# A change to a kernel

A Trainium2 kernel in raw Bass. Each change is traced through the code before it is run; then its result is given, and at the end why.

## The inputs

From the reference program:

~~~python
D_MODEL = 1024
BATCH = 1
SEQ = 128
DEPTH = 2
DEC_BATCH = 1
DEC_SEQ = 128
PAST_LEN = 128
GRID_W = 64
N_EVEN = (DEPTH + 1) // 2
N_ODD = DEPTH // 2
MLA_HEADS = 8
QK_NOPE = 64
QK_ROPE = 32
QK_HEAD = QK_NOPE + QK_ROPE
V_HEAD = 64
Q_LORA = 256
KV_LORA = 128
ROPE_THETA = 10000.0
MLA_WIDTH = MLA_HEADS * V_HEAD
SC_GROUPS = 8
SC_WIDTH = D_MODEL // 2
SC_KERNEL = 3
IN0_WIDTH = Q_LORA + KV_LORA + QK_ROPE + 3 * SC_WIDTH
IN0_SPLITS = (Q_LORA, Q_LORA + KV_LORA, Q_LORA + KV_LORA + QK_ROPE,
              Q_LORA + KV_LORA + QK_ROPE + SC_WIDTH, Q_LORA + KV_LORA + QK_ROPE + 2 * SC_WIDTH)
CONF_KERNEL = 31
D_FF = 2816
N_EXPERTS = 8
TOP_K = 2
D_FF_EXPERT = 3584
Q_BLOCK = 128
EPS = 1e-6
kernel_name = "hybrid_mla_shortconv_conformer_moe_dit_step"
~~~

The reference program's inputs, by name, type and shape:

~~~text
x_prompt: float32 [1, 128, 1024]
x_sample: float32 [1, 128, 1024]
cache_ckv: float32 [1, 1, 128, 128]
cache_kpe: float32 [1, 1, 128, 32]
c: float32 [1, 1024]
c_ctx: float32 [1024]
ada_w: float32 [2, 1024, 6144]
ada_b: float32 [2, 6144]
norm_mix: float32 [2, 1024]
norm_ffn: float32 [2, 1024]
w_in: float32 [1, 1024, 1952]
q_a_norm: float32 [1, 256]
w_qb: float32 [1, 256, 768]
kv_a_norm: float32 [1, 128]
w_kvb: float32 [1, 128, 1024]
q_norm: float32 [1, 96]
k_norm: float32 [1, 96]
w_sc: float32 [1, 3, 512]
w_o: float32 [1, 1024, 1024]
ffn_gu: float32 [1, 1024, 5632]
ffn_down: float32 [1, 2816, 1024]
conv_pw1: float32 [1, 1024, 2048]
conv_pw1_b: float32 [1, 2048]
conv_dw: float32 [1, 31, 1024]
conv_dw_b: float32 [1, 1024]
conv_ln_g: float32 [1, 1024]
conv_ln_b: float32 [1, 1024]
conv_pw2: float32 [1, 1024, 1024]
conv_pw2_b: float32 [1, 1024]
router: float32 [1, 1024, 8]
moe_gu: float32 [1, 8, 1024, 7168]
moe_down: float32 [1, 8, 3584, 1024]
~~~

## The kernel

This version passes the check below. Parts that the changes do not touch are left out, as marked.

~~~python
import concourse.bass as bass
from concourse import mybir
from contextlib import ExitStack
F32 = mybir.dt.float32
F32R = mybir.dt.float32r
I32 = mybir.dt.int32
ALU = mybir.AluOpType
ACT = mybir.ActivationFunctionType
AX = mybir.AxisListType.X
P = 128
D = 1024
KT = D // P
KH = KT // 2
TILES = 2
HEADS, NOPE, ROPE, VH = 8, 64, 32, 64
QK = NOPE + ROPE
# ... lines 17 to 21 left out
D_FF, D_FFE, EXPERTS = 2816, 3584, 8
UNIT = 256
UC = UNIT // P
EPS = 1e-6
SCALE = float(QK) ** -0.5
# ... lines 27 to 31 left out
C_ID, C_BEFORE, C_ONES, C_IOTA = 0, P, 2 * P, 3 * P
# ... lines 33 to 36 left out
C_END = C_SUMB + 2 * P
# ... lines 38 to 56 left out
def plan():
# ... lines 58 to 76 left out
    order.extend([("wo", h, kh) for h in (0, 1) for kh in (0, 1)])
# ... lines 78 to 82 left out
    order.extend([("pw2", h, kh) for h in (0, 1) for kh in (0, 1)])
# ... lines 84 to 86 left out
STREAM = {p: n for n, p in enumerate(ORDER)}
DIRECT = [p for p in ORDER if p[0] == "ada"]
SPLIT = [p for p in ORDER if p[0] != "ada"]
NUM = {p: n for n, p in enumerate(SPLIT)}
DNUM = {p: n for n, p in enumerate(DIRECT)}
N_DENSE = len(ORDER)
N_SPLIT = len(SPLIT)
UNITS_E = D_FFE // UNIT
STREAM_E = ffn_stream(UNITS_E)
NUM_E = {p: n for n, p in enumerate(STREAM_E)}
# ... lines 97 to 102 stand in the diff
def build(nc, t, outs):
    ctx = ExitStack()
    with ctx:
        def sb(name, shape, dt=F32, where=None):
            return (where or ctx).enter_context(nc.sbuf_tensor(name, shape, dt))
        ring = ExitStack()
        raw = sb("raw", [P, RAWS, PIECE], where=ring)
# ... lines 110 to 114 left out
        hidH = sb("hidH", [P, KT, TILES * P], F32R)
        hidL = sb("hidL", [P, KT, TILES * P], F32R)
        gate = sb("gate", [P, TILES, D])
        ph = ExitStack()
        upH = sb("upH", [P, 2, UC, TILES * P], F32R, where=ph)
        upL = sb("upL", [P, 2, UC, TILES * P], F32R, where=ph)
        ph.close()
        ph = ExitStack()
        vTpad = sb("vTpad", [P, SCC, TILES, P + 2], where=ph)
        ph.close()
        sb("up_space", [P, 4 * UC * TILES * P])
        const = sb("const", [P, C_END])
# ... lines 127 to 134 left out
        router_w = sb("router_w", [P, KT, EXPERTS])
        ph = ExitStack()
        z0 = sb("z0", [P, TILES, Z0], where=ph)
        kv_lat = sb("kv_lat", [P, 3, KV_LORA], where=ph)
        kpe_c = sb("kpe_c", [P, ROPE], where=ph)
        kv_gain = sb("kv_gain", [P, KV_LORA], where=ph)
        q_gain = sb("q_gain", [P, QK], where=ph)
        k_gain = sb("k_gain", [P, QK], where=ph)
        vals = sb("vals", [P, 3, HEADS, VH], where=ph)
        qT = sb("qT", [QK, TILES, HEADS, P], where=ph)
        kT = sb("kT", [QK, 3, HEADS, P], where=ph)
        work = sb("work", [P, 3 * HEADS * P], where=ph)
        ph.close()
        ph = ExitStack()
        act = sb("act", [P, 2, TILES, UNIT], where=ph)
        ph.close()
        ph = ExitStack()
        ag = sb("ag", [P, 2, TILES, 512], where=ph)
        uT = sb("uT", [P, KT, TILES, P + 2 * PAD], where=ph)
        sg = sb("sg", [P, UC, TILES, P], where=ph)
        sq = sb("sq", [P, KT, TILES * P], where=ph)
        diag = sb("diag", [P, DIAGS, P], where=ph)
        stat = sb("stat", [P, 2, TILES * P], where=ph)
        pw2_b = sb("pw2_b", [1, D], where=ph)
        ph.close()
# ... lines 160 to 176 stand in the diff
        bank = ctx.enter_context(nc.psum_tensor("bank", [P, 8, 512], F32))
        ident = const[:, C_ID:C_ID + P]
        hid4 = hid[:, :, :].rearrange("p k (t n) -> p k t n", t=TILES)
        xhat = hid[:, :, :].rearrange("p k n -> p (k n)").rearrange("p (t d) -> p t d", t=TILES)
        stage = hid[:, :, :].rearrange("p k n -> p (k n)").rearrange("p (w t n) -> p w t n", w=2, t=TILES)
        gbT = gate[:, :, :].rearrange("p t d -> p (t d)")[:, 0:SCC * TILES * P].rearrange(
# ... lines 183 to 191 left out
        def S(name):
            if name not in sems:
                sems[name] = ctx.enter_context(nc.semaphore(name))
            return sems[name]
# ... lines 196 to 204 left out
        def cat(ap):
            return ap.rearrange("p a b -> p (a b)")
# ... lines 207 to 220 left out
        def width(piece):
# ... lines 222 to 225 left out
            if piece[0] == "win" and piece[1] == 0:
                return KH * Z0
            return PIECE
        def gu_parts(w_gu, ff, u, kh):
            v = w_gu.rearrange("(h k p) n -> h p k n", p=P, k=KH)[kh]
            return v[:, :, u * UNIT:(u + 1) * UNIT], v[:, :, ff + u * UNIT:ff + (u + 1) * UNIT]
        def col_part(w, kh, c0, cw):
            return w.rearrange("(h k p) n -> h p k n", p=P, k=KH)[kh][:, :, c0:c0 + cw]
# ... lines 234 to 237 left out
        def _(sp):
            def load(n, piece):
# ... lines 240 to 248 left out
                if kind in ("ffn", "pw1") and piece[1] != "d":
                    w, ff = (t["ffn_gu"][0], D_FF) if kind == "ffn" else (t["conv_pw1"][0], D)
                    dst = w_slot(raw, slot, (KH, 2, UNIT))
                    g, u = gu_parts(w, ff, piece[2], "ab".index(piece[1]))
                    sp.dma_start(dst[:, :, 0, :], g).then_inc(arrived, 16)
                    sp.dma_start(dst[:, :, 1, :], u).then_inc(arrived, 16)
                    return 32
                if kind == "ffn":
                    dst = w_slot(raw, slot, (UC, D))
                    src = t["ffn_down"][0].rearrange("(u c p) n -> u p c n", p=P, c=UC)[piece[2]]
                elif kind == "ada":
                    (l, c), kh = piece[1], piece[2]
                    dst = w_slot(raw, slot, (KH, 512))
                    src = col_part(t["ada_w"][l], kh, c * 512, 512)
                elif kind == "win":
                    c0, cw = W_CHUNK[piece[1]]
                    dst = w_slot(raw, slot, (KH, cw))
                    src = col_part(t["w_in"][0], piece[2], c0, cw)
                elif kind == "qb":
                    dst = w_slot(raw, slot, (2, HEADS * QK))
                    src = t["w_qb"][0].rearrange("(k p) n -> p k n", p=P)
                elif kind == "kvb":
                    dst = w_slot(raw, slot, (1, D))
                    src = t["w_kvb"][0].rearrange("(k p) n -> p k n", p=P)
                else:
                    w = t["w_o"][0] if kind == "wo" else t["conv_pw2"][0]
                    dst = w_slot(raw, slot, (KH, 512))
                    src = col_part(w, piece[2], piece[1] * 512, 512)
                sp.dma_start(dst, src).then_inc(arrived, 16)
# ... lines 278 to 280 left out
            def expert_load(e, first, i, free):
# ... lines 282 to 285 left out
                if kind == "d":
                    src = t["moe_down"][0].rearrange("e (u c p) n -> e u p c n", p=P, c=UC)
                    sp.dma_start(w_slot(raw, slot, (UC, D)), src[bass.ds(e, 1), u]).then_inc(arrived, 16)
                else:
                    kh = "ab".index(kind)
                    v = t["moe_gu"][0].rearrange("e (h k p) n -> e h p k n", p=P, k=KH)[bass.ds(e, 1), kh]
                    dst = w_slot(raw, slot, (KH, 2, UNIT))
                    c0 = u * UNIT
                    sp.dma_start(dst[:, :, 0, :], v[:, :, :, c0:c0 + UNIT]).then_inc(arrived, 16)
                    sp.dma_start(dst[:, :, 1, :], v[:, :, :, D_FFE + c0:D_FFE + c0 + UNIT]).then_inc(arrived, 16)
            def experts(passes):
# ... lines 297 to 308 left out
                with sp.Fori(1 if lead else 0, EXPERTS) as e:
                    for i in range(PER_E):
                        expert_load(e, first, i,
                                    lambda: sp.wait_ge(S("piece_used"), e * PER_E + (split + i - RAWS + 1)))
# ... lines 313 to 327 left out
        def expert_value(first, i):
# ... lines 329 to 331 left out
            passes = (first - N_DENSE) // (EXPERTS * PER_E)
            return slot_total(slot) + passes * EXPERTS * per + within, per
        @block.gpsimd
        def _(pool):
# ... lines 336 to 341 left out
            def gate_bias(i):
                l, c0 = i // 2, (2 if i % 2 == 0 else 5) * D
                src = t["ada_b"][l:l + 1, c0:c0 + D].partition_broadcast(P)
# ... lines 345 to 348 left out
                for tt in range(TILES):
                    pool.dma_start(gate[:, tt, :], src).then_inc(S("gate_bias"), 16)
# ... lines 351 to 366 left out
        def _(a):
            st = Steps(a)
            a.dma_start(const[:, :], t["table"]).then_inc(S("const_in"), 16)
# ... lines 370 to 379 left out
            for name, src in rows.items():
                a.dma_start(prow[ROWS[name]:ROWS[name] + src.shape[0], 0, :], src).then_inc(S("rows_in"), 16)
            a.dma_start(prow[0:96, 1, :], t["ada_b"].rearrange("l (r f) -> (l r) f", f=P)).then_inc(S("rows_in"), 16)
            for half in range(2):
                src = t["conv_dw"][0].rearrange("j (r f) -> (j r) f", f=P)[half * 124:(half + 1) * 124, :]
                a.dma_start(prow[0:124, 2 + half, :], src).then_inc(S("rows_in"), 16)
# ... lines 386 to 394 left out
            def high_part(n, w=PIECE):
# ... lines 396 to 399 left out
                a.activation(high[:, n % SPLITS, 0:w], raw[:, m % RAWS, 0:w], ACT.Copy).then_inc(S("high_ready"), 1)
# ... lines 401 to 457 left out
            def head_transposes_out(i):
                dst = qT[:, i] if i < 2 else kT[:, i - 2]
# ... lines 460 to 463 left out
            def values_out(i):
                b0 = (4, 0, 2)[i]
                a.wait_ge(S("heads_in"), 3 + i)
                src = cat(bank[:, b0:b0 + 2, :]).rearrange("p (h d) -> p h d", h=HEADS)[:, :, NOPE:]
# ... lines 468 to 524 left out
            for u in range(n_units):
# ... lines 526 to 534 left out
                for v in ([u - 1] if u >= 1 else []) + ([u] if u + 1 == n_units else []):
# ... lines 536 to 538 left out
                    src = bank[:, 6, :].rearrange("p (t c n) -> p c t n", t=TILES, c=UC)
                    st.mark(a.activation(upH[:, v % 2].rearrange("p c (t n) -> p c t n", t=TILES), src, ACT.Copy),
# ... lines 541 to 544 left out
            def glu_gate(u):
# ... lines 546 to 548 left out
                for c in range(UC):
                    k = u * UC + c
                    src = bank[:, 4:6, (UC + c) * P:(UC + c + 1) * P]
                    st.mark(a.activation(sg[:, c], src, ACT.Sigmoid,
# ... lines 553 to 562 left out
            for u in range(4):
# ... lines 564 to 568 left out
                for tt in range(TILES):
                    st.mark(a.activation(ag[:, u % 2, tt, :], bank[:, 2 * (u % 2) + tt, :], ACT.Copy), "ag_ready")
# ... lines 571 to 575 left out
            for k in range(DVE_TILES, KT):
                for j in range(TAPS):
# ... lines 578 to 580 left out
                    st.mark(a.activation(diag[:, i % DIAGS, :], ident, ACT.Copy,
# ... lines 582 to 598 left out
            for tt in range(TILES):
                st.mark(a.activation(hidH[:, :, tt * P:(tt + 1) * P], hid4[:, :, tt, :], ACT.Copy), "hid_high")
            named("pw2", 1, 1)
            def first_expert(kind, u):
# ... lines 603 to 606 left out
                a.activation(high[:, m % SPLITS, :], raw[:, n % RAWS, :], ACT.Copy).then_inc(S("high_ready"), 1)
# ... lines 608 to 611 left out
            first_expert("a", 1)
            for tt in range(TILES):
                a.wait_ge(S("tok_T"), tt + 1)
                st.mark(a.activation(tokH[:, tt, :], cat(bank[:, 2 * tt:2 * tt + 2, :]), ACT.Copy), "tok_high")
            a.wait_ge(S("top2_diff"), 1)
            st.mark(a.activation(small[:, 2:4], small[:, 0:2], ACT.Exp), "top2_exp")
# ... lines 618 to 632 stand in the diff
                    value, per = expert_value(first, i)
                    a.wait_ge(S(f"raw_in{n % RAWS}"), e * per + value)
                    a.wait_ge(S("piece_used"), e * PER_E + (m - SPLITS + 1))
                    a.activation(high[:, m % SPLITS, :], raw[:, n % RAWS, :], ACT.Copy).then_inc(S("high_ready"), 1)
                def silu(e, u):
                    a.wait_ge(S("piece_used"), e * PER_E + (split + NUM_E[("b", u)] + 1))
                    a.activation(eact[:, u % 2, :], bank[:, u % 2, 0:UNIT], ACT.Silu).then_inc(S("e_silu"), 1)
                def act_high(e, w):
                    a.wait_ge(S("e_T"), e * UNITS_E + (ge * UNITS_E + w + 1))
                    if w >= 2:
                        a.wait_ge(S("piece_used"), e * PER_E + (split + NUM_E[("d", w - 2)] + 1))
                    a.activation(upH[:, w % 2, :, 0:P], bank[:, 2 + w % 2, 0:UNIT].rearrange(
                        "p (c n) -> p c n", c=UC), ACT.Copy).then_inc(S("e_high"), 1)
                def parts(e, i0, i1, last=True):
                    for i in range(i0, i1):
                        if i < PER_E:
# ... lines 649 to 670 stand in the diff
                            S("out_high"), 1)
                    if not last:
                        parts(e, PER_E + LEAD - 1, PER_E + LEAD, last)
                        silu(e + 1, 0)
# ... lines 675 to 687 stand in the diff
            with a.If(most > 1):
                experts(N_DENSE + EXPERTS * PER_E, N_SPLIT + EXPERTS * PER_E, 1)
        @block.vector
        def _(v):
            st = Steps(v)
# ... lines 693 to 698 left out
            def mean_square(i):
                v.wait_ge(S("sum_sq"), 2 * i + 2)
                st.do(v.tensor_scalar(small[:, 0:2], small[:, 16:18], 1.0 / D, EPS, ALU.mult, ALU.add), "ms_ready")
# ... lines 702 to 706 left out
            def gain_scale(i):
# ... lines 708 to 710 left out
                st.do(v.scalar_tensor_tensor(aff[:, :, :], mod[:, l, 2 * w + 1], 1.0, g, ALU.add, ALU.mult),
                      "aff_ready")
            def modulate_context(i):
                l, w = i // 2, i % 2
                v.wait_ge(S("xhat_T"), i + 1)
                for k in range(KT):
                    st.mark(v.tensor_scalar(hid4[:, k, 0, :], bank[:, k // 4, (k % 4) * P:(k % 4 + 1) * P],
                                            aff[:, k, 0:1], mod[:, l, 2 * w, k, 0:1], ALU.mult, ALU.add),
                            "hid_ctx" if k == KT - 1 else "hid_parts")
            def hidden_low(high_count):
                for tt in range(TILES):
                    v.wait_ge(S("hid_high"), high_count + tt + 1)
                    st.mark(v.tensor_tensor(hidL[:, :, tt * P:(tt + 1) * P], hid4[:, :, tt, :],
                                            hidH[:, :, tt * P:(tt + 1) * P].bitcast(F32), ALU.subtract), "hid_low")
# ... lines 725 to 732 left out
            def mod_out(chunk, b):
                l, c = chunk
                v.wait_ge(S("ada_summed"), ada_n[0])
                dst = mod[:, l, {0: 0, 1: 1, 3: 2, 4: 3}[c // 2], (c % 2) * 4:(c % 2) * 4 + 4, :]
                bias = ada_bT[:, l * 48 + c * 4:l * 48 + c * 4 + 4].unsqueeze(2).to_broadcast([P, 4, 2])
                st.do(v.tensor_tensor(dst, bank[:, b, 0:8].rearrange("p (k c) -> p k c", c=2), bias, ALU.add),
                      "ada_out")
            def gate_out(chunk, b):
                c0 = (chunk[1] % 2) * 512
# ... lines 742 to 744 left out
                for tt in range(TILES):
                    dst = gate[:, tt, c0:c0 + 512]
                    st.do(v.tensor_tensor(dst, bank[:, b + tt, :], dst, ALU.add), "ada_out")
            def residual():
                for tt in range(TILES):
                    st.mark(v.tensor_tensor(xhat[:, tt, :], cat(bank[:, 2 + 2 * tt:4 + 2 * tt, :]), gate[:, tt, :],
                                            ALU.mult), "res_part")
                for tt in range(TILES):
                    v.wait_ge(S("res_part"), st.n["res_part"] - 1 + tt)
                    st.mark(v.tensor_tensor(x[:, tt, :], x[:, tt, :], xhat[:, tt, :], ALU.add), "residual")
# ... lines 755 to 761 left out
            for j, chunk in enumerate(ADA_FIRST):
# ... lines 763 to 809 left out
            def heads_in(i):
                dst = heads_raw[:, i % 2]
                if i >= 2:
                    v.wait_ge(S("heads_T"), 2 * (i - 1))
                if i < 2:
# ... lines 815 to 818 left out
                    src = bank[:, 2 * i:2 * i + 2, 0:4 * QK]
                    st.do(v.tensor_copy(dst.rearrange("p (a h) d -> p a (h d)", a=2), src), "heads_in")
                else:
# ... lines 822 to 827 left out
                    src = cat(bank[:, b0:b0 + 2, :]).rearrange("p (h d) -> p h d", h=HEADS)[:, :, 0:NOPE]
# ... lines 829 to 909 left out
            for c in range(SCC):
                for j in range(3):
                    w = par[:, ROWS["w_sc"] + j * SCC + c:ROWS["w_sc"] + j * SCC + c + 1]
                    src = vTpad[:, c, :, j:j + P]
                    dst = hid4[:, 4 + c, :, :]
# ... lines 915 to 953 left out
            for u in range(n_units):
# ... lines 955 to 967 left out
                for w in ([u - 1] if u >= 1 else []) + ([u] if u + 1 == n_units else []):
                    v.wait_ge(S("ffn_high"), w + 1)
                    src = bank[:, 6, :].rearrange("p (t c n) -> p c t n", t=TILES, c=UC)
# ... lines 971 to 995 left out
            def conv_taps(ks, j0, j1):
                for j in range(j0, j1):
                    for k in ks:
                        dst = hid4[:, k, :, :]
                        src = uT[:, k, :, j:j + P]
# ... lines 1001 to 1044 left out
            st.do(v.tensor_scalar(stat[:, 0, :], bank[:, 1, 0:TILES * P], 1.0 / D, EPS, ALU.mult, ALU.add), "ln_part")
# ... lines 1046 to 1072 left out
            iota8 = const[:, C_IOTA:C_IOTA + EXPERTS].unsqueeze(1).to_broadcast([P, TILES, EXPERTS])
            def wide(c0):
                return small[:, c0:c0 + TILES].unsqueeze(2).to_broadcast([P, TILES, EXPERTS])
            def first_of_max(logits, c_max, c_idx, out):
                st.do(v.tensor_reduce(small[:, c_max:c_max + TILES], r(logits), AX, ALU.max), "route_part")
                st.do(v.tensor_tensor(r(EQ), r(logits), wide(c_max), ALU.is_equal), "route_part")
                st.do(v.scalar_tensor_tensor(r(EQ), r(EQ), -float(EXPERTS), iota8, ALU.mult, ALU.add), "route_part")
                st.do(v.tensor_reduce(small[:, c_idx:c_idx + TILES], r(EQ), AX, ALU.min), "route_part")
                st.do(v.tensor_scalar(small[:, c_idx:c_idx + TILES], small[:, c_idx:c_idx + TILES],
                                      float(EXPERTS), None, ALU.add), "route_part")
                st.do(v.tensor_tensor(r(out), iota8, wide(c_idx), ALU.is_equal), "route_part")
            v.wait_ge(S("logits"), 1)
            st.do(v.tensor_copy(r(LG), bank[:, 6, 0:TILES * EXPERTS].rearrange("p (t e) -> p t e", t=TILES)),
                  "route_part")
            first_of_max(LG, 8, 12, MASK1)
            st.do(v.scalar_tensor_tensor(r(LG2), r(MASK1), -3.0e38, r(LG), ALU.mult, ALU.add), "route_part")
            first_of_max(LG2, 10, 12, MASK2)
            st.do(v.tensor_tensor(small[:, 0:2], small[:, 10:12], small[:, 8:10], ALU.subtract), "top2_diff")
            st.do(v.tensor_tensor(r(M), r(MASK1), r(MASK2), ALU.add), "chosen")
            v.wait_ge(S("top2_exp"), 1)
            st.do(v.tensor_scalar(small[:, 4:6], small[:, 2:4], 1.0, None, ALU.add), "route_part")
# ... lines 1094 to 1097 left out
            st.do(v.tensor_tensor(r(G), r(MASK1), r(MASK2), ALU.add), "route_part")
            st.do(v.tensor_copy(route[:, 0:EXPERTS, 2:4].rearrange("p e t -> p t e"), r(G)), "route_part")
# ... lines 1100 to 1102 left out
            pos = bank[:, 6, 0:TILES * EXPERTS].rearrange("p (t e) -> p t e", t=TILES)
            st.do(v.scalar_tensor_tensor(r(POS), pos, 1.0, r(M), ALU.add, ALU.mult), "route_part")
            st.do(v.tensor_scalar(route[:, 0:EXPERTS, 0:2].rearrange("p e t -> p t e"), r(POS), -1.0, None, ALU.add),
                  "route_part")
            st.do(v.tensor_reduce(small[:, 14:15], bank[:, 6, 16:16 + EXPERTS], AX, ALU.max), "route_part")
            st.do(v.tensor_copy(flag[0:1, 0:1], small[0:1, 14:15]), "flag_ready")
            def tokens_low():
                for tt in range(TILES):
                    v.wait_ge(S("tok_high"), tt + 1)
                    st.mark(v.tensor_tensor(tokL[:, tt, :], cat(bank[:, 2 * tt:2 * tt + 2, :]),
                                            tokH[:, tt, :].bitcast(F32), ALU.subtract), "tok_low")
                v.wait_ge(S("tok_T"), TILES)
                v.wait_ge(S("logits"), 1)
                st.do(v.memset(xhat[:, :, :], 0.0), "y_part")
            def experts(first, split, passes):
                ge = passes * EXPERTS
# ... lines 1119 to 1135 stand in the diff
                    v.wait_ge(S("high_ready"), e * PER_E + (m + 1))
                    v.tensor_tensor(low[:, n % RAWS, :], raw[:, n % RAWS, :],
                                    high[:, m % SPLITS, :].bitcast(F32), ALU.subtract).then_inc(S("low_ready"), 1)
                def up(e, u):
                    v.wait_ge(S("e_silu"), e * UNITS_E + (ge * UNITS_E + u + 1))
                    v.tensor_tensor(eact[:, u % 2, :], eact[:, u % 2, :], bank[:, u % 2, UNIT:2 * UNIT],
                                    ALU.mult).then_inc(S("e_act"), 1)
                def act_low(e, w):
                    v.wait_ge(S("e_high"), e * UNITS_E + (ge * UNITS_E + w + 1))
                    v.tensor_tensor(upL[:, w % 2, :, 0:P],
                                    bank[:, 2 + w % 2, 0:UNIT].rearrange("p (c n) -> p c n", c=UC),
                                    upH[:, w % 2, :, 0:P].bitcast(F32), ALU.subtract).then_inc(S("e_low"), 1)
                def parts(e, i0, i1, last=True):
                    for i in range(i0, i1):
                        if i < PER_E:
# ... lines 1151 to 1162 stand in the diff
                    act_low(e, UNITS_E - 1)
                    parts(e, PER_E + 2, PER_E + LEAD - 1, last)
                    v.tensor_copy(gcol[:, :], route[:, bass.ds(e, 1), :].rearrange("p a b -> p (a b)")
                                  ).then_inc(S("gcol_ready"), 1)
                    for h in range(2):
                        v.wait_ge(S("out_high"), e * 2 + (2 * ge + h + 1))
                        v.tensor_tensor(outL[:, h * 512:(h + 1) * 512], bank[:, 4 + h, :],
                                        outH[:, h * 512:(h + 1) * 512].bitcast(F32), ALU.subtract).then_inc(
                                            S("out_low"), 1)
                    if not last:
                        parts(e, PER_E + LEAD - 1, PER_E + LEAD, last)
                        up(e + 1, 0)
                    v.wait_ge(S("gcol_ready"), e + (ge + 1))
                    for tt in range(TILES):
                        for h in range(2):
                            i = 2 * tt + h
                            ys = xhat[:, tt, h * 512:(h + 1) * 512]
                            v.wait_ge(S("scattered"), e * 4 + (4 * ge + i + 1))
                            v.scalar_tensor_tensor(ys, bank[:, 4 + i, :], gcol[:, 2 + tt:3 + tt], ys, ALU.mult,
                                                   ALU.add).then_inc(S("y_part"), 1)
                    v.wait_ge(S("y_part"), e * 4 + (4 * ge + 5))
                pick_of(0)
                if passes:
                    parts(0, 0, LEAD)
                else:
                    tokens_low()
# ... lines 1189 to 1197 stand in the diff
                experts(N_DENSE + EXPERTS * PER_E, N_SPLIT + EXPERTS * PER_E, 1)
            for tt in range(TILES):
                st.do(v.tensor_tensor(xhat[:, tt, :], xhat[:, tt, :], gate[:, tt, :], ALU.mult), "y_gated")
                st.do(v.tensor_tensor(x[:, tt, :], x[:, tt, :], xhat[:, tt, :], ALU.add),
                      "y_ready" if tt == 1 else "y_gated")
        @block.tensor
        def _(pe):
# ... lines 1205 to 1207 left out
            def mm3(out, xh, xl, wh, wl, start, stop):
                pe.matmul(out, xh, wh, start=start, stop=False)
                pe.matmul(out, xh, wl, start=False, stop=False)
                return pe.matmul(out, xl, wh, start=False, stop=stop)
            ada_n, ada_outs = [0], [0]
            def ada_rows(chunk, b):
                for kh in range(2):
                    m = STREAM[("ada", chunk, kh)]
                    pe.wait_ge(S(f"raw_in{m % RAWS}"), arrived_value(m))
                    for k in range(KH):
                        last = pe.matmul(bank[32 * k:32 * k + 32, b, :], cond[:, kh * KH + k, :],
                                         w_slot(raw, m % RAWS, (KH, 512))[:, k, :], start=kh == 0, stop=kh == 1)
# ... lines 1220 to 1224 left out
            def mod_sum(b):
                ada_n[0] += 1
                pe.wait_ge(S("ada4_ready"), ada_n[0])
                for k in range(4):
                    last = pe.matmul(bank[:, b, 2 * k:2 * k + 2], ada4[:, k * P:(k + 1) * P],
                                     const[:, C_SUM2:C_SUM2 + 2], start=True, stop=True)
                st.mark(last, "ada_summed")
                ada_outs[0] += 1
            def gate_sum(b):
                ada_n[0] += 1
                pe.wait_ge(S("ada4_ready"), ada_n[0])
                for tt in range(TILES):
                    last = pe.matmul(bank[:, b + tt, :], const[:, C_SUMB + tt * P:C_SUMB + (tt + 1) * P],
# ... lines 1238 to 1240 left out
            def transpose_x(i):
                pe.wait_ge(S("xhat_ready"), 2 * i + 2)
                for tt in range(TILES):
                    for k in range(KT):
                        last = pe.transpose(bank[:, 2 * tt + k // 4, (k % 4) * P:(k % 4 + 1) * P],
                                            xhat[:, tt, k * P:(k + 1) * P], ident)
                st.mark(last, "xhat_T")
            def linear(pieces, cw, out_bank):
                for kh, piece in enumerate(pieces):
                    n = NUM[piece]
                    taken(n)
                    for k in range(KH):
                        kk = kh * KH + k
                        for tt in range(TILES):
                            sl = slice(tt * P, (tt + 1) * P)
                            last = mm3(bank[:, out_bank(tt), 0:cw], hidH[:, kk, sl], hidL[:, kk, sl],
                                       w_slot(high, n % SPLITS, (KH, cw))[:, k, :],
                                       w_slot(low, low_slot(n), (KH, cw))[:, k, :], kk == 0, kk == KT - 1)
# ... lines 1259 to 1262 left out
            pe.transpose(bank[:, 7, 0:NROWS], prow[0:NROWS, 0, :], ident[0:NROWS, 0:NROWS])
            pe.transpose(bank[:, 6, 0:96], prow[0:96, 1, :], ident[0:96, 0:96])
            for half in range(2):
                last = pe.transpose(bank[:, 6, 96 + half * 124:96 + (half + 1) * 124], prow[0:124, 2 + half, :],
                                    ident[0:124, 0:124])
# ... lines 1268 to 1271 left out
            for j, chunk in enumerate(ADA_FIRST):
# ... lines 1273 to 1382 left out
            for h in range(HEADS):
                for j, src in enumerate((2, 1)):
                    c0 = (h % 2) * 256 + j * P
# ... lines 1386 to 1388 left out
            def prob_T(g):
# ... lines 1390 to 1392 left out
                for m in range(4):
                    if g < 2:
                        src = prob_c[:, 4 * g + m, :]
                    else:
                        hh, j = divmod(4 * (g - 2) + m, 2)
                        src = prob_l[:, hh, j * P:(j + 1) * P]
# ... lines 1399 to 1451 left out
            def gate_up(u, kh, n):
                taken(n)
                for k in range(KH):
                    kk = kh * KH + k
                    for tt in range(TILES):
                        sl = slice(tt * P, (tt + 1) * P)
                        last = mm3(bank[:, tt, :], hidH[:, kk, sl], hidL[:, kk, sl],
                                   w_slot(high, n % SPLITS, (KH, 512))[:, k, :],
                                   w_slot(low, low_slot(n), (KH, 512))[:, k, :], kk == 0, kk == KT - 1)
                last.then_inc(S("piece_used"), 1)
# ... lines 1462 to 1515 left out
            for u in range(4):
                if u >= 2:
                    pe.wait_ge(S("ag_ready"), TILES * (u - 1))
                for kh in range(2):
                    n = NUM[("pw1", "ab"[kh], u)]
                    taken(n)
                    for k in range(KH):
                        kk = kh * KH + k
# ... lines 1524 to 1576 left out
            for k in range(KT):
                last = pe.matmul(bank[:, 0, 0:TILES * P], const[:, C_ONES:C_ONES + P], hid[:, k, :],
# ... lines 1579 to 1581 left out
            for k in range(KT):
                last = pe.matmul(bank[:, 1, 0:TILES * P], const[:, C_ONES:C_ONES + P], sq[:, k, :],
# ... lines 1584 to 1587 left out
            for tt in range(TILES):
                for h in range(2):
                    pe.matmul(bank[:, 2 + 2 * tt + h, :], const[0:1, C_ONES:C_ONES + P],
                              pw2_b[0:1, h * 512:(h + 1) * 512], start=True, stop=False)
            pe.wait_ge(S("hid_low"), 12)
            for h in range(2):
                for kh in range(2):
                    n = NUM[("pw2", h, kh)]
                    taken(n)
                    for k in range(KH):
                        kk = kh * KH + k
                        for tt in range(TILES):
                            sl = slice(tt * P, (tt + 1) * P)
                            last = mm3(bank[:, 2 + 2 * tt + h, :], hidH[:, kk, sl], hidL[:, kk, sl],
                                       w_slot(high, n % SPLITS, (KH, 512))[:, k, :],
                                       w_slot(low, low_slot(n), (KH, 512))[:, k, :], False, kk == KT - 1)
# ... lines 1604 to 1612 left out
            for tt in range(TILES):
                for k in range(KT):
                    last = pe.matmul(bank[:, 6, tt * EXPERTS:(tt + 1) * EXPERTS], hid[:, k, tt * P:(tt + 1) * P],
                                     router_w[:, k, :], start=k == 0, stop=k == KT - 1)
            st.mark(last, "logits")
            for tt in range(TILES):
                for k in range(KT):
                    last = pe.transpose(bank[:, 2 * tt + k // 4, (k % 4) * P:(k % 4 + 1) * P],
                                        hid[:, k, tt * P:(tt + 1) * P], ident)
# ... lines 1622 to 1624 left out
            before = const[:, C_BEFORE:C_BEFORE + P]
            ones = const[:, C_ONES:C_ONES + P]
            pe.matmul(bank[:, 6, 0:EXPERTS], before, rt[:, M, 0], start=True, stop=True)
            pe.matmul(bank[:, 6, EXPERTS:2 * EXPERTS], ones, rt[:, M, 0], start=True, stop=False)
            pe.matmul(bank[:, 6, EXPERTS:2 * EXPERTS], before, rt[:, M, 1], start=False, stop=True)
            pe.matmul(bank[:, 6, 2 * EXPERTS:3 * EXPERTS], ones, rt[:, M, 0], start=True, stop=False)
            st.mark(pe.matmul(bank[:, 6, 2 * EXPERTS:3 * EXPERTS], ones, rt[:, M, 1], start=False, stop=True),
                    "slots")
            ada_read()
            gate_sum(4)
            pe.wait_ge(S("flag_ready"), 1)
# ... lines 1636 to 1669 stand in the diff
                        pe.wait_ge(S("e_low"), e * UNITS_E + (ge * UNITS_E + u - 1))
                    for c in range(UC):
                        last = pe.transpose(bank[:, 2 + u % 2, c * P:(c + 1) * P],
                                            eact[:, u % 2, c * P:(c + 1) * P], ident)
                    last.then_inc(S("e_T"), 1)
                def e_down(e, u):
                    m = split + NUM_E[("d", u)]
                    ready(e, m)
                    pe.wait_ge(S("e_low"), e * UNITS_E + (ge * UNITS_E + u + 1))
                    for c in range(UC):
                        for h in range(2):
                            last = mm3(bank[:, 4 + h, :], upH[:, u % 2, c, 0:P], upL[:, u % 2, c, 0:P],
                                       w_slot(high, m % SPLITS, (UC, D))[:, c, h * 512:(h + 1) * 512],
# ... lines 1683 to 1726 stand in the diff
                experts(N_DENSE + EXPERTS * PER_E, N_SPLIT + EXPERTS * PER_E, 1)
NAMES = ["x_prompt", "x_sample", "cache_ckv", "cache_kpe", "c", "c_ctx", "ada_w", "ada_b", "norm_mix", "norm_ffn",
         "w_in", "q_a_norm", "w_qb", "kv_a_norm", "w_kvb", "q_norm", "k_norm", "w_sc", "w_o", "ffn_gu", "ffn_down",
         "conv_pw1", "conv_pw1_b", "conv_dw", "conv_dw_b", "conv_ln_g", "conv_ln_b", "conv_pw2", "conv_pw2_b",
         "router", "moe_gu", "moe_down"]
def constants():
# ... lines 1733 to 1738 left out
    c[:, C_IOTA:C_IOTA + P] = i[None, :]
# ... lines 1740 to 1742 left out
    for axis, pos in enumerate((i // grid_w, i % grid_w)):
# ... lines 1744 to 1754 left out
def kernel(**inputs):
# ... lines 1756 to 1763 left out
    outs = [nc.dram_tensor(f"out{i}", s, F32, kind="ExternalOutput").ap() for i, s in enumerate(shapes)]
# ... lines 1765 to 1767 left out
~~~

## The check

Each version is built for the chip and then run in the instruction-level simulator with its race detector on. The run must end, and the outputs must be finite and agree with the reference within bounds. A version can fail by a data race, a semaphore race, a deadlock, NaN or inf, wrong values, a read of memory that it has not written, or a refusal by the build. The simulator fills memory that was never written with NaN and refuses most reads of bytes that still belong to an earlier tile.

## Change 1, to the kernel above

~~~diff
--- before.py
+++ after.py
@@ -97,6 +97,7 @@
 PER_E = len(STREAM_E)
 assert PER_E % RAWS == 0 and PER_E % SPLITS == 0
 LEAD = 6
+PAIR = 2
 def ahead(u):
     return 3 * u + 4 if u else LEAD
 W_CHUNK = {0: (0, Z0), 1: (Z0, SC), 2: (Z0 + SC, SC), 3: (Z0 + 2 * SC, SC)}
@@ -160,17 +161,15 @@
         ph = ExitStack()
         tokH = sb("tokH", [P, TILES, D], F32R, where=ph)
         tokL = sb("tokL", [P, TILES, D], F32R, where=ph)
-        slotH = sb("slotH", [P, KT, P], F32R, where=ph)
-        slotL = sb("slotL", [P, KT, P], F32R, where=ph)
         outH = sb("outH", [P, D], F32R, where=ph)
         outL = sb("outL", [P, D], F32R, where=ph)
         eact = sb("eact", [P, 2, UNIT], where=ph)
-        pick = sb("pick", [P, TILES, P], where=ph)
-        pickR = sb("pickR", [P, TILES, P], F32R, where=ph)
-        backR = sb("backR", [P, TILES, P], F32R, where=ph)
+        pick = sb("pick", [P, TILES, PAIR * P], where=ph)
+        pickR = sb("pickR", [P, TILES, PAIR * P], F32R, where=ph)
+        backR = sb("backR", [P, PAIR, TILES, P], F32R, where=ph)
         route = sb("route", [P, EXPERTS, 4], where=ph)
         rt = sb("rt", [P, 16, TILES, EXPERTS], where=ph)
-        ecol = sb("ecol", [P, 4], where=ph)
+        ecol = sb("ecol", [P, PAIR, 4], where=ph)
         gcol = sb("gcol", [P, 4], where=ph)
         flag = sb("flag", [1, 1], I32, where=ph)
         ph.close()
@@ -618,15 +617,14 @@
             def experts(first, split, passes):
                 ge = passes * EXPERTS
                 def picked(e):
-                    a.wait_ge(S("pick_ready"), e + (ge + 1))
-                    a.activation(pickR[:, :, :], pick[:, :, :], ACT.Copy).then_inc(S("pickR_ready"), 1)
-                def gather_out(e):
-                    for part, dst in enumerate((slotH, slotL)):
-                        for kh in range(2):
-                            i = 2 * part + kh
-                            a.wait_ge(S("gathered"), e * 4 + (4 * ge + i + 1))
-                            a.activation(cat(dst[:, kh * KH:(kh + 1) * KH, :]), bank[:, (6, 0)[part] + kh, :],
-                                         ACT.Copy).then_inc(S("slot_ready"), 1)
+                    a.wait_ge(S("pick_ready"), e + (ge + PAIR))
+                    a.activation(pickR[:, :, :], pick[:, :, :], ACT.Copy).then_inc(S("pickR_ready"), PAIR)
+                def gather_out(e, part):
+                    dst = (hidH, hidL)[part]
+                    for q in range(4):
+                        a.wait_ge(S("gathered"), e * 4 + (4 * ge + 4 * part + q + 1))
+                        a.activation(cat(dst[:, 2 * q:2 * q + 2, :]), bank[:, (6, 7, 0, 1)[q], :],
+                                     ACT.Copy).then_inc(S("slot_ready"), 1)
                 def part(e, kind, u):
                     i = NUM_E[(kind, u)]
                     n, m = first + i, split + i
@@ -649,22 +647,25 @@
                             part(e, *STREAM_E[i])
                         elif not last:
                             part(e + 1, *STREAM_E[i - PER_E])
-                def body(e, last):
+                def body(e, which, last):
                     for u in range(1, UNITS_E):
                         parts(e, ahead(u - 1), ahead(u), last)
                         silu(e, u)
                         act_high(e, u - 1)
-                        if u == 5:
-                            a.wait_ge(S("back_T"), e + (ge + 1))
-                            a.activation(cat(backR[:, :, :]), bank[:, 6, 0:TILES * P], ACT.Copy).then_inc(
-                                S("back_ready"), 1)
-                        if u == 7 and not last:
+                        if u == 5 and which == 0:
+                            a.wait_ge(S("back_T"), e + (ge + PAIR))
+                            a.activation(backR[:, :, :, :].rearrange("p w t n -> p (w t n)"), bank[:, 6, :],
+                                         ACT.Copy).then_inc(S("back_ready"), PAIR)
+                        if u == 7 and which == 1 and not last:
                             picked(e + 1)
                     parts(e, ahead(UNITS_E - 1), PER_E + 2, last)
                     act_high(e, UNITS_E - 1)
-                    if not last:
-                        gather_out(e + 1)
-                    parts(e, PER_E + 2, PER_E + LEAD - 1, last)
+                    if which == 1 and not last:
+                        gather_out(e + 1, 0)
+                    parts(e, PER_E + 2, PER_E + LEAD - 2, last)
+                    if which == 1 and not last:
+                        gather_out(e + 1, 1)
+                    parts(e, PER_E + LEAD - 2, PER_E + LEAD - 1, last)
                     for h in range(2):
                         a.wait_ge(S("piece_used"), e * PER_E + (split + PER_E))
                         a.activation(outH[:, h * 512:(h + 1) * 512], bank[:, 4 + h, :], ACT.Copy).then_inc(
@@ -675,13 +676,16 @@
                 if passes:
                     parts(0, 0, LEAD)
                 picked(0)
-                gather_out(0)
+                gather_out(0, 0)
+                gather_out(0, 1)
                 if not passes:
                     parts(0, 3, LEAD)
                 silu(0, 0)
-                with a.Fori(0, EXPERTS - 1) as e:
-                    body(e, False)
-                body(EXPERTS - 1, True)
+                with a.Fori(0, EXPERTS - PAIR - 1, PAIR) as e:
+                    body(e, 0, False)
+                    body(e + 1, 1, False)
+                body(EXPERTS - 2, 0, False)
+                body(EXPERTS - 1, 1, True)
             experts(N_DENSE, N_SPLIT, 0)
             a.wait_ge(S("flag_ready"), 1)
             most = a.value_load(flag[0:1, 0:1], min_val=0, max_val=TILES * P)
@@ -1119,17 +1123,18 @@
                 def pick_of(e):
                     def count(m):
                         return e * 3 + (3 * ge + m)
-                    v.tensor_copy(ecol[:, :], route[:, bass.ds(e, 1), :].rearrange("p a b -> p (a b)")
-                                  ).then_inc(S("ecol_ready"), 1)
+                    v.tensor_copy(ecol[:, :, :], route[:, bass.ds(e, PAIR), :]).then_inc(S("ecol_ready"), 1)
                     v.wait_ge(S("ecol_ready"), count(1))
-                    v.tensor_scalar(ecol[:, 0:2], ecol[:, 0:2], -float(passes * P), None, ALU.add).then_inc(
-                        S("ecol_ready"), 1)
-                    v.wait_ge(S("ecol_ready"), count(2))
-                    v.tensor_scalar(pick[:, 0, :], const[:, C_IOTA:C_IOTA + P], ecol[:, 0:1], None,
-                                    ALU.is_equal).then_inc(S("ecol_ready"), 1)
-                    v.tensor_scalar(pick[:, 1, :], const[:, C_IOTA:C_IOTA + P], ecol[:, 1:2], None,
-                                    ALU.is_equal).then_inc(S("pick_ready"), 1)
-                    v.wait_ge(S("pick_ready"), e + (ge + 1))
+                    v.tensor_scalar(ecol[:, :, 0:2], ecol[:, :, 0:2], -float(passes * P), None, ALU.add).then_inc(
+                        S("ecol_ready"), 2)
+                    v.wait_ge(S("ecol_ready"), count(3))
+                    for w in range(PAIR):
+                        for tt in range(TILES):
+                            last = w == PAIR - 1 and tt == TILES - 1
+                            v.tensor_scalar(pick[:, tt, w * P:(w + 1) * P], const[:, C_IOTA:C_IOTA + P],
+                                            ecol[:, w, tt:tt + 1], None, ALU.is_equal).then_inc(
+                                                S("pick_ready" if last else "ecol_ready"), PAIR if last else 1)
+                    v.wait_ge(S("pick_ready"), e + (ge + PAIR))
                 def part(e, kind, u):
                     i = NUM_E[(kind, u)]
                     n, m = first + i, split + i
@@ -1151,12 +1156,12 @@
                             part(e, *STREAM_E[i])
                         elif not last:
                             part(e + 1, *STREAM_E[i - PER_E])
-                def body(e, last):
+                def body(e, which, last):
                     for u in range(1, UNITS_E):
                         parts(e, ahead(u - 1), ahead(u), last)
                         up(e, u)
                         act_low(e, u - 1)
-                        if u == 5 and not last:
+                        if u == 5 and which == 1 and not last:
                             v.wait_ge(S("back_T"), e + (ge + 1))
                             pick_of(e + 1)
                     parts(e, ahead(UNITS_E - 1), PER_E + 2, last)
@@ -1189,9 +1194,11 @@
                     gate_out(ADA_GATE[3][1], 4)
                     parts(0, 3, LEAD)
                 up(0, 0)
-                with v.Fori(0, EXPERTS - 1) as e:
-                    body(e, False)
-                body(EXPERTS - 1, True)
+                with v.Fori(0, EXPERTS - PAIR - 1, PAIR) as e:
+                    body(e, 0, False)
+                    body(e + 1, 1, False)
+                body(EXPERTS - 2, 0, False)
+                body(EXPERTS - 1, 1, True)
             experts(N_DENSE, N_SPLIT, 0)
             most = v.value_load(flag[0:1, 0:1], min_val=0, max_val=TILES * P)
             with v.If(most > 1):
@@ -1636,34 +1643,38 @@
             pe.wait_ge(S("ada4_ready"), ada_n[0])
             def experts(first, split, passes):
                 ge = passes * EXPERTS
-                def gather(e):
-                    pe.wait_ge(S("pickR_ready"), e + (ge + 1))
-                    for part, src in enumerate((tokH, tokL)):
+                def gather(e, part):
+                    src = (tokH, tokL)[part]
+                    if not part:
+                        pe.wait_ge(S("pickR_ready"), e + (ge + PAIR))
+                    for q in range(4):
+                        if not part and q == 2:
+                            pe.wait_ge(S("tok_low"), TILES)
                         if part:
-                            pe.wait_ge(S("tok_low"), TILES)
-                        for kh in range(2):
-                            for k in range(KH):
-                                kk = kh * KH + k
-                                for tt in range(TILES):
-                                    last = pe.matmul(bank[:, (6, 0)[part] + kh, k * P:(k + 1) * P],
-                                                     src[:, tt, kk * P:(kk + 1) * P], pickR[:, tt, :],
-                                                     start=tt == 0, stop=tt == TILES - 1)
-                            last.then_inc(S("gathered"), 1)
+                            pe.wait_ge(S("slot_ready"), e * 4 + (4 * ge + q + 1))
+                        for k in range(2):
+                            kk = 2 * q + k
+                            for tt in range(TILES):
+                                last = pe.matmul(bank[:, (6, 7, 0, 1)[q], k * PAIR * P:(k + 1) * PAIR * P],
+                                                 src[:, tt, kk * P:(kk + 1) * P], pickR[:, tt, :],
+                                                 start=tt == 0, stop=tt == TILES - 1)
+                        last.then_inc(S("gathered"), 1)
                 def ready(e, m):
                     pe.wait_ge(S("low_ready"), e * PER_E + (m + 1))
-                def gate_up(e, u):
+                def gate_up(e, u, which):
                     for kh, kind in enumerate("ab"):
                         m = split + NUM_E[(kind, u)]
                         ready(e, m)
                         for k in range(KH):
                             kk = kh * KH + k
-                            last = mm3(bank[:, u % 2, :], slotH[:, kk, :], slotL[:, kk, :],
+                            last = mm3(bank[:, u % 2, :], hidH[:, kk, which * P:(which + 1) * P], hidL[:, kk, which * P:(which + 1) * P],
                                        w_slot(high, m % SPLITS, (KH, 512))[:, k, :],
                                        w_slot(low, low_slot(m), (KH, 512))[:, k, :], kk == 0, kk == KT - 1)
                         last.then_inc(S("piece_used"), 1)
-                def gate_up_first(e):
-                    pe.wait_ge(S("slot_ready"), e * 4 + (4 * ge + 4))
-                    gate_up(e, 0)
+                def gate_up_first(e, which):
+                    if not which:
+                        pe.wait_ge(S("slot_ready"), e * 4 + (4 * ge + 4 * PAIR))
+                    gate_up(e, 0, which)
                 def e_T(e, u):
                     pe.wait_ge(S("e_act"), e * UNITS_E + (ge * UNITS_E + u + 1))
                     if u >= 2:
@@ -1683,44 +1694,51 @@
                                        w_slot(low, low_slot(m), (UC, D))[:, c, h * 512:(h + 1) * 512],
                                        u == 0 and c == 0, u == UNITS_E - 1 and c == UC - 1)
                     last.then_inc(S("piece_used"), 1)
-                def body(e, last_expert):
+                def body(e, which, last_expert):
                     for u in range(1, UNITS_E):
-                        gate_up(e, u)
+                        gate_up(e, u, which)
                         e_T(e, u - 1)
                         if u == 2:
                             pe.wait_ge(S("y_part"), e * 4 + (4 * ge + 1))
                         if u >= 2:
                             e_down(e, u - 2)
-                        if u == 3:
-                            for tt in range(TILES):
-                                last = pe.transpose(bank[:, 6, tt * P:(tt + 1) * P], pick[:, tt, :], ident)
-                            last.then_inc(S("back_T"), 1)
+                        if u == 3 and not which:
+                            for w in range(PAIR):
+                                for tt in range(TILES):
+                                    c0 = (w * TILES + tt) * P
+                                    last = pe.transpose(bank[:, 6, c0:c0 + P], pick[:, tt, w * P:(w + 1) * P], ident)
+                            last.then_inc(S("back_T"), PAIR)
                     e_T(e, UNITS_E - 1)
-                    if not last_expert:
-                        pe.wait_ge(S("back_ready"), e + (ge + 1))
-                        gather(e + 1)
+                    if which and not last_expert:
+                        gather(e + 1, 0)
                     e_down(e, UNITS_E - 2)
+                    if which and not last_expert:
+                        gather(e + 1, 1)
                     e_down(e, UNITS_E - 1)
                     if not last_expert:
-                        gate_up_first(e + 1)
-                    pe.wait_ge(S("back_ready"), e + (ge + 1))
+                        gate_up_first(e + 1, 1 - which)
+                    if not which:
+                        pe.wait_ge(S("back_ready"), e + (ge + PAIR))
                     pe.wait_ge(S("out_low"), e * 2 + (2 * ge + 2))
                     for tt in range(TILES):
                         for h in range(2):
                             b = 4 + 2 * tt + h
-                            pe.matmul(bank[:, b, :], backR[:, tt, :], outH[:, h * 512:(h + 1) * 512],
+                            pe.matmul(bank[:, b, :], backR[:, which, tt, :], outH[:, h * 512:(h + 1) * 512],
                                       start=True, stop=False)
-                            pe.matmul(bank[:, b, :], backR[:, tt, :], outL[:, h * 512:(h + 1) * 512],
+                            pe.matmul(bank[:, b, :], backR[:, which, tt, :], outL[:, h * 512:(h + 1) * 512],
                                       start=False, stop=True).then_inc(S("scattered"), 1)
                 if passes:
                     pe.wait_ge(S("y_part"), 4 * ge + 1)
-                gather(0)
+                gather(0, 0)
+                gather(0, 1)
                 if not passes:
                     ada_read()
-                gate_up_first(0)
-                with pe.Fori(0, EXPERTS - 1) as e:
-                    body(e, False)
-                body(EXPERTS - 1, True)
+                gate_up_first(0, 0)
+                with pe.Fori(0, EXPERTS - PAIR - 1, PAIR) as e:
+                    body(e, 0, False)
+                    body(e + 1, 1, False)
+                body(EXPERTS - 2, 0, False)
+                body(EXPERTS - 1, 1, True)
             experts(N_DENSE, N_SPLIT, 0)
             most = pe.value_load(flag[0:1, 0:1], min_val=0, max_val=TILES * P)
             with pe.If(most > 1):
~~~

### Trace

1. Hunks in order.
   - `PAIR = 2` is added.
   - SBUF: `slotH` and `slotL` go; `pick`, `pickR`, `backR` and `ecol` hold two experts.
   - ACT: `picked` waits and increments by PAIR. `gather_out(e, part)` fills `hidH`/`hidL` from banks 6, 7, 0, 1. `body` gains `which`; `backR` takes all of bank 6; the loop becomes `Fori(0, 5, 2)` plus two tail bodies.
   - DVE: `pick_of` makes four pick blocks with new `ecol_ready` counts, and runs only for `which == 1`.
   - PE: `gather(e, part)` uses N=256. `gate_up` reads half of `hidH`/`hidL`. Four transposes go to bank 6, `back_ready` is waited for only when `which` is 0, and scatter uses `backR[:, which, tt, :]`.

2. Space. Per partition, 8192 bytes go. `pick`, `pickR` and `backR` each grow by 1024 and `ecol` by 16, for a net 5104 bytes less. Buffers behind `tokL` move down over other conv-phase bytes. Could a new early write hit live conv data? `rt` is first written by DVE after `v.wait_ge(S("logits"), 1)`, and the router matmuls follow pw2 and so consume its results. The printed writes to `route`, `pick`, `eact` and `outH` come later still. Left-out lines show no contrary write that could be judged.

3. Trip counts. `Fori(0, EXPERTS - PAIR - 1, PAIR)` gives e = 0, 2, 4. The bodies are (0,0),(1,1),(2,0),(3,1),(4,0),(5,1), then (6,0),(7,1,last). All eight experts run, on all three engines alike. The largest dynamic slice start is `pick_of(5 + 1)`, `route[:, 6:8, :]`, which ends at 8 and is inside. SP's per-expert load loop is unchanged, and the piece values use e or e+1 as before.

4. `ecol_ready` and `pick_ready`. Per pair the increments on `ecol_ready` are 1, 2, then three single ones: 6 in all, matching `e * 3` at e = 2. The waits are count(1) = 1 and count(3) = 3, then 7 and 9 for the next pair; pass two begins at 24, which equals four pairs of 6. `pick_ready` rises by 2 on the fourth block, so values 2, 4, 6, 8 meet `e + (ge + PAIR)`. The first three blocks precede it on the strict FIFO Vector queue, and ACT's read waits on the last. The in-place 3-D `tensor_scalar` and the `[P,1]` scalars `ecol[:, w, tt:tt+1]` are SBUF operands in one quadrant.

5. Can a compute instruction increment by 2? The Trainium skill's overview summarizes compute semaphores as incrementing by 1. It does not describe a build refusal for a larger compute increment. The counts themselves are exact, so a small doubt remains rather than a demonstrated failure.

6. Reuse of `pick` and `pickR`. DVE at e = 1, u = 5 waits for `back_T >= 2`; PE's four transposes at e = 0, u = 3 raise it by 2. PE had waited for `pickR_ready`, so ACT's read of `pick` was also done. Then `pick_ready` becomes 4, and ACT at u = 7 of e = 1 waits for 2+2 = 4. Its write to `pickR` follows the preceding gather, since ACT has waited for all eight `gathered` counts. e = 7 makes no pick. The order u = 3, u = 5, u = 7 makes no cycle.

7. Gather geometry. Each q covers kk = 2q and 2q+1, with 256 columns each, filling one 512-element bank. `cat(dst[:, 2 * q:2 * q + 2, :])` is 2 by 256, matching in order. The first half is expert e, the second e+1, as `gate_up` slices with `which * P`. The second `start` in a bank clears only bits of an already finished k group, not data, by the Trainium skill's PSUM page. Eight `gathered` and eight `slot_ready` increments per pair equal `e * 4` at e = 2.

8. Are banks 0 and 1 free when part 0 reaches q = 2 and 3? On the first trip PE waits for `tok_low`, whose DVE reads follow `tok_high`, so both readers are done. In the loop, `e_T(e, 13)` waits for `e_act` of u = 13; that follows ACT's silu and DVE's multiply on bank 1, with u = 12 on bank 0 earlier. Part 1 waits for `slot_ready` q+1 before overwriting each bank. Both tail readings close.

9. Are banks 6 and 7 free? Scatter writes 4 to 7. `y_part` at u = 2 is waited for at e*4+1, so DVE has read the previous expert's result before the transposes at u = 3. ACT's bank 6 copy is covered by `back_ready` at the end of the even body; that covers the odd body's gather, where the old wait went. Odd-body scatter to 6 and 7 comes after `gate_up_first(e+1, 0)`, which waits for all eight `slot_ready`. For pass two, PE first waits for `y_part` 33. On first entry `flag_ready` follows DVE's bank 6 reads.

10. Overwriting `hidH`/`hidL`. The last readers are the odd expert's `gate_up(e, 13)`, earlier on PE than the gather whose `gathered` ACT awaits; the Tensor page has matmuls completing in program order. At first entry pw2 read them, and PE had waited for `hid_low` 12, covering DVE. `xhat` aliases `hid`, not these two. The second expert's first gate/up needs no wait, since slots were already complete for its pair.

11. Does splitting the gather close a cycle? With UNITS_E = 14, PER_E = 42, taking the left-out stream order as implied by `ahead`, d12 is piece 40 and d13 is 41. ACT reaches `gather_out(e+1, 0)` after pieces 40 to 43 and `act_high(e, 13)`, whose waits are for `e_T(e, 13)` and d11, both already issued by PE. PE does gather 0, e_down(12), then gather 1, which needs only part 0 drained. ACT's pieces 44 and 45 come next; any wait of theirs on pieces through b13 is met. Piece 46 may need d12, which PE issues before gather 1. `outH` waits for 42 used, and e_down(13) needs `e_low` 14, supplied by DVE's `act_low` before its later parts. No wait points back.

12. `backR`. Bank 6 holds (w, tt) blocks in order w*2+tt, matching the `[PAIR, TILES, P]` layout. ACT at e = 2, u = 5 overwrites it after `back_T` 4, itself after the expert 1 scatter on PE. For odd e the scatter uses data already waited for. `gcol` stays per expert and is unchanged.

13. The riskiest new access is part 0 writing banks 0 and 1 during the previous expert's tail; `pe.wait_ge(S("e_act"), ...)` in `e_T(e, UNITS_E - 1)` closes it. Counts, layouts and reuses all agree. What remains is the increment of 2 and unseen address overlaps, neither shown to fail. The forecast is that the version passes.

Verdict before the run: it passes the check (chance of passing: 88 in 100).

### Result

The version passed the check.

## Why change 1 passed

A near version failed with a data race:

~~~text
PsumBankConflict: PSUM bank conflict (core 0): PE WRITE(bank) and the earlier DVE READ(bank) both use PSUM bank 0, partitions 0-31, and nothing orders them: the earlier instruction is DVE instruction #524 and engine PE is only synchronized with DVE instructions through #523.
Prior Instruction I-5673 : DVE TensorTensor wait:S[tok_high]>=1 out=[dt.float32r@tokL_set:[[2048, 128], [1, 1024]]] in=[dt.float32@bank_set:[[4096, 128], [1, 1024]], dt.float32@tokH_set:[[2048, 128], [1, 1024]]] op=AluOpType.subtract  update:S[tok_low]++1
[cut]
~~~

From that version to this one:

~~~diff
--- before.py
+++ after.py
@@ -1646,9 +1646,9 @@
                 def gather(e, part):
                     src = (tokH, tokL)[part]
-                    if part:
-                        pe.wait_ge(S("tok_low"), TILES)
-                    else:
+                    if not part:
                         pe.wait_ge(S("pickR_ready"), e + (ge + PAIR))
                     for q in range(4):
+                        if not part and q == 2:
+                            pe.wait_ge(S("tok_low"), TILES)
                         if part:
                             pe.wait_ge(S("slot_ready"), e * 4 + (4 * ge + q + 1))
~~~

The place most easily broken is the first gather. Part 0 used to write banks 6 and 7 only. With `bank[:, (6, 7, 0, 1)[q], ...]`, q = 2 and 3 now write banks 0 and 1 in part 0. On entry those banks still hold the token transposes, which `tokens_low` reads through `bank[:, 2 * tt:2 * tt + 2, :]`; tt = 0 is banks 0 and 1.

`pickR_ready` does not cover that read: DVE issues `pick_of(0)` before `tokens_low()`. The near version waited for `tok_low` only under `if part:`, so its part 0 reached bank 0 unordered. The message says this: DVE #524, the `tokL` subtract that increments `tok_low`, reads bank 0, while PE is synchronized only through #523. It does not print the PE instruction; the q = 2 matmul is likely. This version puts `pe.wait_ge(S("tok_low"), TILES)` at `not part and q == 2`, before the first write to bank 0. Part 1 follows on PE, so it needs no second wait.

The unchanged kernel was protected by the same wait, placed before part 1, the only part then using banks 0 and 1. The deciding rule is the message's: two engines on one PSUM bank and quadrant must be ordered. The Trainium skill's PSUM page agrees. In later pairs the `e_act` wait in `e_T` orders the readers of these banks.

The trace in hindsight. The forecast was right. Step 8 decided it: it asks who reads banks 0 and 1 and closes first entry with the `tok_low` wait. Step 13 names the pair tail and `e_act` as the riskiest access; the near run failed at first entry instead, on what step 8 had closed.

Step 1 is false in saying that `pick_of` "runs only for `which == 1`": `pick_of(0)` also runs before the loop.

Step 11 assumed the left-out stream order and an unprinted `SPLITS`; step 2 left the unseen address overlaps open. The pass settles these for the tested run, and step 5's doubt about an increment of 2 for build and simulator only; the chip was not run.

To carry over. When a change moves a gather stage onto PSUM banks that only a later stage used before, move the wait for those banks' earlier readers ahead of the new first write, and check that another wait on the same engine does not merely cover work issued before that read.
